# Folding the pool projection and scale into the pool-branch weight, with reordered weight units, load and cast schedules, and first-group setup

A Trainium2 kernel in raw Bass for eight cores, reviewed for correctness before it was run.

## The reference

~~~python
import math
import jax
import jax.numpy as jnp
from jax import lax
import numpy as np
D_MODEL = 1024
BATCH = 2
SEQ = 16384
DEPTH = 2
DEC_BATCH = 8
DEC_SEQ = 16
PAST_LEN = 1024
CHUNK = 64
WINDOW = 128
N_WIN_CHUNKS = WINDOW // CHUNK
HEAD_DIM = 64
N_Q_HEADS = 8
N_KV_HEADS = 2
GROUP = N_Q_HEADS // N_KV_HEADS
ATTN_WIDTH = N_Q_HEADS * HEAD_DIM
KV_WIDTH = N_KV_HEADS * HEAD_DIM
POOL_WINDOWS = (2, 4, 8, 16)
N_POOL_GROUPS = 4
POOL_WIDTH = 512
POOL_GROUP_DIM = POOL_WIDTH // N_POOL_GROUPS
POOL_MAXW = max(POOL_WINDOWS)
POOL_HIST = POOL_MAXW - 1
N_BRANCHES = 2
IN_WIDTH = ATTN_WIDTH + 2 * KV_WIDTH + POOL_WIDTH + N_BRANCHES * D_MODEL
D_FF = 2816
CONV_WIDTH = 3
CONV_HIST = CONV_WIDTH - 1
EPS = 1e-6
NEG_INF = -1e30
kernel_name = "hybrid_streaming_swa_pool_convffn_step"
def rms_norm(x, g):
    xf = x.astype(jnp.float32)
    y = xf * lax.rsqrt(jnp.mean(xf * xf, axis=-1, keepdims=True) + EPS)
    return (y * g.astype(jnp.float32)).astype(x.dtype)
def alibi_slopes():
    return jnp.asarray([2.0 ** (-8.0 * (h + 1) / N_Q_HEADS) for h in range(N_Q_HEADS)], dtype=jnp.float32)
def alibi_bias(rel):
    b = -alibi_slopes()[:, None, None] * jnp.abs(rel).astype(jnp.float32)[None]
    return b.reshape(N_KV_HEADS, GROUP, rel.shape[0], rel.shape[1])
def sink_softmax_apply(scores, sinks_b, v, eq):
    m = jnp.maximum(scores.max(-1), sinks_b)
    p = jnp.exp(scores - m[..., None])
    denom = p.sum(-1) + jnp.exp(sinks_b - m)
    p = p / denom[..., None]
    return jnp.einsum(eq, p.astype(v.dtype), v)
def swa_prompt(q, k, v, sinks):
    B, S = q.shape[0], q.shape[1]
    n_c = S // CHUNK
    kb_len = (N_WIN_CHUNKS + 1) * CHUNK
    qc = q.reshape(B, n_c, CHUNK, N_KV_HEADS, GROUP, HEAD_DIM)
    pad = ((0, 0), (WINDOW, 0), (0, 0), (0, 0))
    kp = jnp.pad(k, pad).reshape(B, n_c + N_WIN_CHUNKS, CHUNK, N_KV_HEADS, HEAD_DIM)
    vp = jnp.pad(v, pad).reshape(B, n_c + N_WIN_CHUNKS, CHUNK, N_KV_HEADS, HEAD_DIM)
    kb = jnp.concatenate([kp[:, j:j + n_c] for j in range(N_WIN_CHUNKS + 1)], axis=2)
    vb = jnp.concatenate([vp[:, j:j + n_c] for j in range(N_WIN_CHUNKS + 1)], axis=2)
    scores = jnp.einsum('bcqkgd,bcskd->bckgqs', qc, kb).astype(jnp.float32) * (HEAD_DIM ** -0.5)
    rel = WINDOW + jnp.arange(CHUNK)[:, None] - jnp.arange(kb_len)[None, :]
    key_pos = jnp.arange(n_c)[:, None] * CHUNK - WINDOW + jnp.arange(kb_len)[None, :]
    valid = key_pos >= 0
    scores = jnp.where(valid[None, :, None, None, None, :], scores + alibi_bias(rel), NEG_INF)
    sk = sinks.astype(jnp.float32).reshape(N_KV_HEADS, GROUP, 1)
    out = sink_softmax_apply(scores, sk, vb, 'bckgqs,bcskd->bcqkgd')
    return out.reshape(B, S, ATTN_WIDTH)
def swa_sample(q, k_new, v_new, cache_k, cache_v, sinks):
    B, T = q.shape[0], q.shape[1]
    kk = jnp.concatenate([cache_k, k_new.astype(cache_k.dtype)], axis=1)
    vv = jnp.concatenate([cache_v, v_new.astype(cache_v.dtype)], axis=1)
    qg = q.reshape(B, T, N_KV_HEADS, GROUP, HEAD_DIM)
    scores = jnp.einsum('btkgd,bskd->bkgts', qg, kk).astype(jnp.float32) * (HEAD_DIM ** -0.5)
    rel = WINDOW + jnp.arange(T)[:, None] - jnp.arange(WINDOW + T)[None, :]
    scores = scores + alibi_bias(rel)
    sk = sinks.astype(jnp.float32).reshape(N_KV_HEADS, GROUP, 1)
    out = sink_softmax_apply(scores, sk, vv, 'bkgts,bskd->btkgd')
    return out.reshape(B, T, ATTN_WIDTH), kk[:, -WINDOW:], vv[:, -WINDOW:]
def pool_mixer(p_ext, pos, w_pool, pool_scale):
    B, L, C = p_ext.shape
    T = L - POOL_HIST
    f = p_ext.astype(jnp.float32)
    cs = jnp.cumsum(f, axis=1)
    cs_pad = jnp.pad(cs, ((0, 0), (POOL_MAXW, 0), (0, 0)))
    means = []
    for g, w in enumerate(POOL_WINDOWS):
        lo, hi = g * POOL_GROUP_DIM, (g + 1) * POOL_GROUP_DIM
        win = cs[:, POOL_HIST:, lo:hi] - cs_pad[:, POOL_MAXW - w + POOL_HIST:POOL_MAXW - w + L, lo:hi]
        cnt = jnp.minimum(pos + 1, w).astype(jnp.float32)[None, :, None]
        means.append(win / cnt)
    d = (jnp.concatenate(means, axis=-1) - f[:, POOL_HIST:]).reshape(B, T, N_POOL_GROUPS, POOL_GROUP_DIM)
    y = jnp.einsum('btgc,gcd->btgd', d, w_pool.astype(jnp.float32)).reshape(B, T, C)
    y = y * pool_scale.astype(jnp.float32)
    return y.astype(p_ext.dtype)
def conv_ffn(xn, conv_hist, w_up, conv_w, conv_b, w_down):
    h = xn @ w_up
    T = h.shape[1]
    h_ext = jnp.concatenate([conv_hist.astype(h.dtype), h], axis=1)
    hc = conv_b
    for j in range(CONV_WIDTH):
        hc = hc + conv_w[j] * h_ext[:, j:j + T]
    gate, val = jnp.split(hc, 2, axis=-1)
    y = (jax.nn.gelu(gate, approximate=False) * val) @ w_down
    return y, h_ext[:, -CONV_HIST:]
def trunk_layer(x, pos, kv_cache, pool_hist, conv_hist, lp):
    B, T = x.shape[0], x.shape[1]
    xn = rms_norm(x, lp['norm_mix'])
    proj = xn @ lp['w_in']
    cuts = [ATTN_WIDTH, ATTN_WIDTH + KV_WIDTH, ATTN_WIDTH + 2 * KV_WIDTH, ATTN_WIDTH + 2 * KV_WIDTH + POOL_WIDTH]
    q, k, v, pin, gates = jnp.split(proj, cuts, axis=-1)
    q = rms_norm(q.reshape(B, T, N_Q_HEADS, HEAD_DIM), lp['q_norm'])
    k = rms_norm(k.reshape(B, T, N_KV_HEADS, HEAD_DIM), lp['k_norm'])
    v = v.reshape(B, T, N_KV_HEADS, HEAD_DIM)
    if kv_cache is None:
        a = swa_prompt(q, k, v, lp['sinks'])
        k_state, v_state = k[:, -WINDOW:], v[:, -WINDOW:]
    else:
        a, k_state, v_state = swa_sample(q, k, v, kv_cache[0], kv_cache[1], lp['sinks'])
    p_ext = jnp.concatenate([pool_hist.astype(pin.dtype), pin], axis=1)
    pl = pool_mixer(p_ext, pos, lp['w_pool'], lp['pool_scale'])
    pool_state = p_ext[:, -POOL_HIST:]
    ya = a @ lp['w_br_attn']
    yb = pl @ lp['w_br_pool']
    g = jax.nn.sigmoid(gates.reshape(B, T, N_BRANCHES, D_MODEL) + lp['gate_bias'])
    mix = (g[:, :, 0] * ya + g[:, :, 1] * yb) @ lp['w_out']
    x = x + mix
    y, conv_state = conv_ffn(rms_norm(x, lp['norm_ffn']), conv_hist, lp['w_up'], lp['conv_w'], lp['conv_b'], lp['w_down'])
    x = x + y
    return x, k_state, v_state, pool_state, conv_state
def setup_inputs(seed: int = 0) -> dict:
    key = jax.random.key(seed)
    ks = jax.random.split(key, 24)
    def nrm(k, shape, scale):
        return jax.random.normal(k, shape, jnp.float32) * scale
    return {
        'x_prompt': nrm(ks[0], (BATCH, SEQ, D_MODEL), 1.0),
        'x_sample': nrm(ks[1], (DEC_BATCH, DEC_SEQ, D_MODEL), 1.0),
        'cache_k': nrm(ks[2], (DEPTH, DEC_BATCH, WINDOW, N_KV_HEADS, HEAD_DIM), 1.0),
        'cache_v': nrm(ks[3], (DEPTH, DEC_BATCH, WINDOW, N_KV_HEADS, HEAD_DIM), 1.0),
        'state_pool': nrm(ks[4], (DEPTH, DEC_BATCH, POOL_HIST, POOL_WIDTH), 1.0),
        'state_conv': nrm(ks[5], (DEPTH, DEC_BATCH, CONV_HIST, 2 * D_FF), 1.0),
        'norm_mix': 1.0 + nrm(ks[6], (DEPTH, D_MODEL), 0.05),
        'w_in': nrm(ks[7], (DEPTH, D_MODEL, IN_WIDTH), D_MODEL ** -0.5),
        'q_norm': 1.0 + nrm(ks[8], (DEPTH, HEAD_DIM), 0.05),
        'k_norm': 1.0 + nrm(ks[9], (DEPTH, HEAD_DIM), 0.05),
        'sinks': nrm(ks[10], (DEPTH, N_Q_HEADS), 1.0),
        'w_pool': nrm(ks[11], (DEPTH, N_POOL_GROUPS, POOL_GROUP_DIM, POOL_GROUP_DIM), POOL_GROUP_DIM ** -0.5),
        'pool_scale': 1.0 + nrm(ks[12], (DEPTH, POOL_WIDTH), 0.05),
        'w_br_attn': nrm(ks[13], (DEPTH, ATTN_WIDTH, D_MODEL), ATTN_WIDTH ** -0.5),
        'w_br_pool': nrm(ks[14], (DEPTH, POOL_WIDTH, D_MODEL), POOL_WIDTH ** -0.5),
        'gate_bias': nrm(ks[15], (DEPTH, N_BRANCHES, D_MODEL), 0.01),
        'w_out': nrm(ks[16], (DEPTH, D_MODEL, D_MODEL), D_MODEL ** -0.5),
        'norm_ffn': 1.0 + nrm(ks[17], (DEPTH, D_MODEL), 0.05),
        'w_up': nrm(ks[18], (DEPTH, D_MODEL, 2 * D_FF), D_MODEL ** -0.5),
        'conv_w': nrm(ks[19], (DEPTH, CONV_WIDTH, 2 * D_FF), CONV_WIDTH ** -0.5),
        'conv_b': nrm(ks[20], (DEPTH, 2 * D_FF), 0.01),
        'w_down': nrm(ks[21], (DEPTH, D_FF, D_MODEL), D_FF ** -0.5),
    }
def reference(x_prompt, x_sample, cache_k, cache_v, state_pool, state_conv,
              norm_mix, w_in, q_norm, k_norm, sinks, w_pool, pool_scale,
              w_br_attn, w_br_pool, gate_bias, w_out, norm_ffn, w_up, conv_w, conv_b, w_down):
    B, S = x_prompt.shape[0], x_prompt.shape[1]
    DB, T = x_sample.shape[0], x_sample.shape[1]
    pos_p = jnp.arange(S)
    pos_s = PAST_LEN + jnp.arange(T)
    zero_pool = jnp.zeros((B, POOL_HIST, POOL_WIDTH), x_prompt.dtype)
    zero_conv = jnp.zeros((B, CONV_HIST, 2 * D_FF), x_prompt.dtype)
    xp, xs = x_prompt, x_sample
    kp_l, vp_l, pp_l, cp_l = [], [], [], []
    ks_l, vs_l, ps_l, cs_l = [], [], [], []
    for l in range(DEPTH):
        lp = {
            'norm_mix': norm_mix[l], 'w_in': w_in[l], 'q_norm': q_norm[l], 'k_norm': k_norm[l],
            'sinks': sinks[l], 'w_pool': w_pool[l], 'pool_scale': pool_scale[l],
            'w_br_attn': w_br_attn[l], 'w_br_pool': w_br_pool[l], 'gate_bias': gate_bias[l],
            'w_out': w_out[l], 'norm_ffn': norm_ffn[l], 'w_up': w_up[l], 'conv_w': conv_w[l],
            'conv_b': conv_b[l], 'w_down': w_down[l],
        }
        xp, kp, vp, pp, cp = trunk_layer(xp, pos_p, None, zero_pool, zero_conv, lp)
        xs, ks_, vs_, ps_, cs_ = trunk_layer(xs, pos_s, (cache_k[l], cache_v[l]), state_pool[l], state_conv[l], lp)
        kp_l.append(kp); vp_l.append(vp); pp_l.append(pp); cp_l.append(cp)
        ks_l.append(ks_); vs_l.append(vs_); ps_l.append(ps_); cs_l.append(cs_)
    k_prompt = jnp.stack(kp_l, axis=0)
    v_prompt = jnp.stack(vp_l, axis=0)
    pool_prompt = jnp.stack(pp_l, axis=0)
    conv_prompt = jnp.stack(cp_l, axis=0)
    k_sample = jnp.stack(ks_l, axis=0)
    v_sample = jnp.stack(vs_l, axis=0)
    pool_sample = jnp.stack(ps_l, axis=0)
    conv_sample = jnp.stack(cs_l, axis=0)
    return (xp, xs, k_prompt, v_prompt, pool_prompt, conv_prompt, k_sample, v_sample, pool_sample, conv_sample)
~~~

## The kernel before

This version passed the check below.

Parts that the change does not touch are left out, as marked.

~~~python
from contextlib import ExitStack
import numpy as np
import concourse.bass as bass
import concourse.mybir as mybir
from concourse.bass_utils import run_bass_kernel_spmd
F32 = mybir.dt.float32
BF16 = mybir.dt.bfloat16
ACTF = mybir.ActivationFunctionType
ALU = mybir.AluOpType
NCORES = 8
D = 1024
OWN_TILES = 32
HALO_TILES = 3
NPT = OWN_TILES + HALO_TILES
TS = 16
NSLOT = 6
UEL = 4096
NXS = 8
XW = 530
EPS = 1e-6
DFF = 2816
NCH = 44
UNITS_PER_LAYER = 28
PVL = 218
# ... lines 25 to 27 left out
class Sched:
    ENGS = ["pe", "act", "dve", "pool", "sp"]
    def __init__(self, nc, es, nsem=4):
# ... lines 31 to 36 left out
        for e in self.ENGS:
            self.eng_sems[e] = [es.enter_context(nc.semaphore(f"sem_{e}{i}")) for i in range(nsem)]
# ... lines 39 to 53 left out
    def dma(self, eng, fn, reads=(), writes=(), stream=None, is_output=False):
# ... lines 55 to 58 left out
        if stream not in self.stream_sem:
            self.stream_sem[stream] = self.es.enter_context(self.nc.semaphore(f"dsem_{stream}"))
# ... lines 61 to 66 left out
    def _analyze(self):
# ... lines 68 to 72 left out
        for op in self.ops:
# ... lines 74 to 101 left out
            K = dict(eng_K[op.eng])
# ... lines 103 to 139 left out
    def emit(self):
        eng_ops = self._analyze()
        nc = self.nc
        self.stats = {e: (len(eng_ops[e]), sum(len(o.waits) for o in eng_ops[e])) for e in self.ENGS}
        def run(eh, name):
            for op in eng_ops[name]:
                for Dp in op.waits:
                    eh.wait_ge(Dp.sig[0], Dp.sig[1])
                ins = op.fn(eh)
                if op.sig is not None:
                    ins.then_inc(op.sig[0], op.sig[2])
            if name == "sp":
                for s in sorted(self.out_streams):
                    eh.wait_ge(self.stream_sem[s], 16 * self.stream_cnt[s])
        with nc.Block() as block:
            @block.tensor
            def _(e):
                run(e, "pe")
            @block.scalar
            def _(e):
                run(e, "act")
            @block.vector
            def _(e):
                run(e, "dve")
            @block.gpsimd
            def _(e):
                run(e, "pool")
            @block.sync
            def _(e):
                run(e, "sp")
def unit_sizes():
    sz = [4096, 2560, 4096]
    sz += [4096] * 6
    sz += [4096, 4096]
    sz += [4096] * 11
    sz += [4096] * 5 + [2048]
    return sz
U_Q, U_KVP, U_PIN = 0, 1, 2
U_YB, U_G1 = 3, 4
U_YA, U_G0 = 6, 7
U_OUT = 9
U_UP = 11
U_DN = 22
def build_nc():
    nc = bass.Bass("TRN2", target_bir_lowering=False)
    def din(name, shape, dt=F32):
        return nc.dram_tensor(name, list(shape), dt, kind="ExternalInput").ap()
    def dout(name, shape, dt=F32):
        return nc.dram_tensor(name, list(shape), dt, kind="ExternalOutput").ap()
    xp = din("xp", [NPT * 128, D])
    xsm = din("xsm", [TS, D])
    wun = din("wun", [2 * UNITS_PER_LAYER, 128, UEL])
    pvec = din("pvec", [128, 2 * PVL])
    biasA_d = din("biasA", [128, 8, 128])
    biasB_d = din("biasB", [128, 8, 128])
    tcur_d = din("tcur", [128, 4, 128])
    tprev_d = din("tprev", [128, 4, 128])
    tfirst_d = din("tfirst", [128, 4, 128])
    bones_d = din("bones", [128, 128])
    ident_d = din("ident", [128, 128])
    hv_d = din("hv", [128, 2])
    ckT_d = din("ckT", [2, 128, 128])
    cv_d = din("cv", [2, 128, 128])
    sph_d = din("sph", [2, 128, 512])
    scT_d = din("scT", [2, 128, NCH, 2])
    cktm_d = din("cktm", [2, 128, 128])
    yp_o = dout("yp", [OWN_TILES * 128, D])
    ys_o = dout("ys", [TS, D])
    kTo_o = dout("kTo", [2, 128, 128])
    vo_o = dout("vo", [2, 128, 128])
    po_o = dout("po", [2, 128, 512])
    co_o = dout("co", [2, 128, NCH, 2])
    kTs_o = dout("kTs", [2, 128, TS])
    kcp_o = dout("kcp", [2, 128 - TS, 128])
    vs_o = dout("vs", [2, 128, 128])
    ps_o = dout("pso", [2, TS, 512])
    cs_o = dout("cso", [2, 128, NCH, 2])
    xmid = nc.dram_tensor("xmid", [NPT * 128 + TS, D], F32, kind="Internal").ap()
    wsc = nc.dram_tensor("wsc", [2 * UNITS_PER_LAYER, 128, UEL], BF16, kind="Internal").ap()
    USZ = unit_sizes()
    es = ExitStack()
    with es:
        def sb(name, shape, dt):
            return es.enter_context(nc.sbuf_tensor(name, list(shape), dt))
        S = Sched(nc, es)
        xsl = [sb(f"xsl{i}", [128, D], F32) for i in range(NXS)]
        xh = [sb(f"xh{i}", [128, D], BF16) for i in range(4)]
        ssq = sb("ssq", [128, 4], F32)
        srs = sb("srs", [128, 4], F32)
# ... lines 229 to 232 left out
        kcar = [sb(f"kcar{i}", [128, 128], BF16) for i in range(2)]
        kcache = [sb(f"kcache{l}", [128, 128], BF16) for l in range(2)]
        sq = [sb(f"sq{i}", [128, 512], BF16) for i in range(2)]
        srt = [sb(f"srt{i}", [128, 512], F32) for i in range(2)]
        Vw = sb("Vw", [128, 4, 128], BF16)
        Vcar = [sb(f"Vcar{i}", [128, 128], BF16) for i in range(2)]
        Vcache = [sb(f"Vcache{l}", [128, 128], BF16) for l in range(2)]
        one64 = sb("one64", [128, 64], BF16)
        hv64 = sb("hv64", [128, 64], BF16)
        pinw = sb("pinw", [128, 4, 512], BF16)
        pincar = [sb(f"pincar{i}", [128, 512], BF16) for i in range(2)]
        pinhist = [sb(f"pinhist{l}", [128, 512], BF16) for l in range(2)]
        dT = sb("dT", [128, 4, 512], BF16)
        plT = sb("plT", [128, 4, 512], BF16)
        PT = [sb(f"PT{i}", [128, 2, 2, 4, 128], BF16) for i in range(4)]
        aT = sb("aT", [128, 4, 512], BF16)
        s0b = sb("s0b", [128, 512], F32)
        s1b = sb("s1b", [128, 512], F32)
        mixT = sb("mixT", [128, 8, 512], BF16)
        mixF = mixT[:].rearrange("p k t -> p (k t)").bitcast(F32)
        rden = [mixF[:, i * 512:(i + 1) * 512] for i in range(4)]
        rdr = [[f"mixT{2 * i}", f"mixT{2 * i + 1}"] for i in range(4)]
        ug = [sb(f"ug{i}", [128, 512], F32) for i in range(2)]
# ... lines 256 to 259 left out
        ctmp = sb("ctmp", [128, NCH], F32)
        pv = sb("pv", [128, 2 * PVL], F32)
        esink = sb("esink", [128, 8], F32)
        epst = sb("epst", [128, 1], F32)
# ... lines 264 to 281 left out
        psb = [es.enter_context(nc.psum_tensor(f"psb{i}", [128, 512], F32)) for i in range(8)]
        pstate = {"i": 0}
        held = set()
        def pbank():
            i = min((b for b in range(8) if b not in held), key=lambda b: S.touch.get(f"ps{b}", -1 - (8 - b)))
            S.touch[f"ps{i}"] = len(S.ops)
            pstate["i"] = (pstate["i"] + 1) % 8
            return i
        def pvc(l, off, n=1):
            return pv[:, l * PVL + off: l * PVL + off + n]
        OFF_G = [0, 8]; OFF_GB = [16, 24]; OFF_PS = 32
        OFF_CW = [36, 80, 124]; OFF_CB = 168; OFF_GQ = 212; OFF_GK = 213; OFF_SK = 214
        def const_load(nm, dst, src):
            S.dma("pool", lambda e, dst=dst, src=src: e.dma_start(out=dst[:], in_=src), writes=[nm], stream="c_" + nm[:5] + nm[-1])
        def bias_stage(X):
            return actF[:, X * 1024:(X + 1) * 1024], t1r[2 * X] + t1r[2 * X + 1]
        def bias_load():
            for X, src in enumerate((biasA_d, biasB_d)):
                stg, rr = bias_stage(X)
                S.dma("sp", lambda e, stg=stg, src=src: e.dma_start(out=stg, in_=src.rearrange("p h q -> p (h q)")),
                      writes=rr, stream=f"ebst{X}")
        def late_setup():
          for (nm, dst, src) in (("tcur", tcur, tcur_d), ("tprev", tprev, tprev_d), ("tfirst", tfirst, tfirst_d)):
              const_load(nm, dst, src)
          for l in range(2):
            S.dma("pool", lambda e, l=l: e.dma_start(out=kcache[l][:], in_=ckT_d[l]), writes=[f"kcache{l}"], stream="c_kc")
            S.dma("pool", lambda e, l=l: e.dma_start(out=Vcache[l][:], in_=cv_d[l]), writes=[f"Vcache{l}"], stream="c_vc")
            S.dma("pool", lambda e, l=l: e.dma_start(out=pinhist[l][:], in_=sph_d[l]), writes=[f"pinhist{l}"], stream="c_ph")
            S.dma("sp", lambda e, l=l: e.dma_start(out=hist[("s", l)][:], in_=scT_d[l]), writes=[f"hists{l}"], stream=f"setuph{l}")
            S.op("pool", lambda e, l=l: e.memset(hist[("p", l)][:], 0.0), writes=[f"histp{l}"])
        def state_copies():
          for l in range(2):
            S.dma("sp", lambda e, l=l: e.dma_start(out=vs_o[l, 0:128 - TS, :], in_=cv_d[l, TS:128]),
                  stream=f"st_v{l}", is_output=True)
            S.dma("sp", lambda e, l=l: e.dma_start(out=kcp_o[l], in_=cktm_d[l, TS:128, :]),
                  stream=f"st_k{l}", is_output=True)
        def small_setup():
            S.op("dve", lambda e: e.tensor_copy(out=hv64[:], in_=hvt[:, 0:1].to_broadcast([128, 64])), reads=["hvt"], writes=["hv64"])
            for X, eb in enumerate((ebA, ebB)):
                stg, rr = bias_stage(X)
                S.op("act", lambda e, stg=stg, eb=eb: e.activation(out=eb[:].rearrange("p h q -> p (h q)"), in_=stg, func=ACTF.Exp),
                     reads=rr, writes=[f"eb{X}"])
            for l in range(2):
                S.op("act", lambda e, l=l: e.activation(out=esink[:, l * 4:(l + 1) * 4], in_=pvc(l, OFF_SK, 4), func=ACTF.Exp),
                     reads=["pv"], writes=["esink"])
        groups = []
        HB = (66, 2)
        for l in range(2):
            nh = HB[l]
            hr = l + 1
            hdr = [dict(kind="m", n=TS + nh, nh=nh, hrow=hr, halo=False, first=False, last=False)]
            own = [dict(kind="p", n=128, row=r, halo=(r < HALO_TILES), first=(r == HALO_TILES), last=(r == NPT - 1))
                   for r in range(hr + 1, NPT)]
            nl = 3 if l == 0 else 2
# ... lines 336 to 340 left out
            for gi, take in enumerate(takes):
# ... lines 342 to 353 left out
                else:
                    grp["segs"] = [(0, c, "p")]
                groups.append(grp)
        useq = [(grp["idx"], grp["l"], u) for grp in groups for u in range(UNITS_PER_LAYER)]
        wst = {"next": 0, "cast": 0}
        pendw = {}
        NCAST = 4
        def issue_cast():
            u, part = divmod(wst["cast"], 4)
            if u >= UNITS_PER_LAYER:
                return
            gu = UNITS_PER_LAYER + u
            n = USZ[u]
            ps = slice(part * 32, part * 32 + 32)
            S.dma("pool", lambda e: e.dma_start(out=wsc[gu, ps, 0:n], in_=wun[gu, ps, 0:n]),
                  writes=[f"wsc{gu}_{part}"], stream=f"wc{wst['cast'] % NCAST}")
            wst["cast"] += 1
        def issue_load():
            i = wst["next"]
            if i >= len(useq):
                return
            wst["next"] = i + 1
            g, l, u = useq[i]
            slot = i % NSLOT
            gu = l * UNITS_PER_LAYER + u
            n = USZ[u]
            if l == 0 and g <= u % 3:
                S.dma("pool", lambda e: e.dma_start(out=wslot[slot][:, 0:n], in_=wun[gu, :, 0:n]),
                      writes=[f"ws{slot}"], stream=f"wp{slot}")
                if g == u % 3:
                    pendw[i] = lambda: S.dma("sp", lambda e: e.dma_start(out=wsc[gu, :, 0:n], in_=wslot[slot][:, 0:n]),
                          reads=[f"ws{slot}"], writes=[f"wsc{gu}"], stream=f"ww{slot}")
            else:
                S.dma("sp", lambda e: e.dma_start(out=wslot[slot][:, 0:n], in_=wsc[gu, :, 0:n]),
                      reads=[f"wsc{gu}"] if l == 0 else [f"wsc{gu}_{p}" for p in range(4)], writes=[f"ws{slot}"], stream=f"ws{slot}")
            if l == 0 and g >= 3 and i % 4 != 3:
                issue_cast()
        ucur = {"i": 0}
        class WU:
            def __init__(self):
                self.base = ucur["i"]
                self.nd = 0
                self.fin = set()
            def get(self, u):
                i = self.base + u
                if i in pendw:
                    pendw.pop(i)()
                slot = i % NSLOT
                return wslot[slot], f"ws{slot}"
            def done(self, u):
                self.fin.add(u)
                while self.nd in self.fin:
                    self.nd += 1
                    issue_load()
        def xs_of(t):
            return xsl[t["slot"]], f"x{t['slot']}"
        occ = {s: [] for s in range(NXS)}
        for grp in groups:
            for t in (grp["kv"] + grp["tiles"] if grp["l"] == 0 else grp["kv"] + grp["tiles"]):
                occ[t["slot"]].append(t)
        xfree = []
        def load_next(s, *parts):
# ... lines 416 to 419 left out
            l = t["l"]
            def ld(p0, n, src, rd, k):
                S.dma("sp", lambda e: e.dma_start(out=xt[p0:p0 + n, :], in_=src), reads=rd, writes=[xr],
                      stream=xr if k == 0 else xr + "b")
# ... lines 424 to 502 left out
        def stage_B(l, grp, W):
            N = grp["N"]
# ... lines 505 to 621 left out
            dn = lambda i: attn_den(l, tiles[i], i, i) if i < ns else None
            ao = lambda i: attn_out(l, tiles[i], i, i) if i < ns else None
            ev = []
            e1 = lambda m: ev.append(stage_E1(l, grp, W, m))
# ... lines 626 to 628 left out
            kvt = [lambda t=t: kv_tile(t) for t in grp["kv"]]
            if grp["lead"]:
                kv_k()
                if l == 0:
                    for f in kvt:
                        f()
                    kvt = []
                    for ti, t in enumerate(tiles):
                        norm_post(l, 0, t, ti)
            k_job()
            q_job(0)
            q_job(1)
            for f in kvt:
                f()
            tj(0)
            q_job(2)
            q_job(3)
            tj(1)
            k_state_out()
            tj(2)
            m0 = sc(0)
            tj(3)
            m0()
            W.done(U_PIN)
            m1 = sc(1)
            pool_toep(l, grp, ns - 1)
            m1()
            m2 = sc(2)
            pool_proj(l, grp, W)
            m2()
            dn(0)
            e1(0)
            sc(3)()
            dn(1)
            e1(1)
            dn(2)
            dn(3)
            e1(2)
# ... lines 667 to 673 left out
            for m in range(8):
                stage_E2(l, grp, W, m)
        def cstart(l, grp):
            return 0
        def subs_of(l, t):
            one, hv = (one64, "one64"), (hv64, "hv64")
            car = [((kcar[i][:], f"kcar{i}"), (Vcar[i][:], f"Vcar{i}"), (pincar[i][:], f"pincar{i}")) for i in range(2)]
            w, col, n = t["wslot"], t["col"], t["n"]
            def own(w, c, nk):
                return ((kTw[:, c:c + nk], "kTw"), (Vw[0:nk, w, :], f"Vw{w}"), (pinw[0:nk, w, :], f"pinw{w}"))
# ... lines 684 to 693 left out
            else:
                prev = own(w - 1, col - 128, 128)
            hp = t["halo"] or t["first"]
            return [dict(o=0, n=n, nk=n, qo=0, prev=prev, cur=own(w, col, n), op=hv if hp else one,
                         oc=hv if t["halo"] else one, first=t["first"])]
        def pool_toep(l, grp, ti):
            t = grp["tiles"][ti]
            n = t["n"]
            cs = slice(t["col"], t["col"] + n)
            bk = pbank()
            pv4 = psb[bk][:].rearrange("p (g t) -> p g t", g=4)
            for s_ in subs_of(l, t):
                (pp, ppr), (pc, pcr) = s_["prev"][2], s_["cur"][2]
                nk = s_["nk"]
                oo = slice(s_["o"], s_["o"] + s_["n"])
                qq = slice(s_["qo"], s_["qo"] + s_["n"])
                tc_tab, tcr = (tfirst, "tfirst") if s_["first"] else (tcur, "tcur")
                for g in range(4):
                    S.op("pe", lambda e, g=g, pp=pp, pv4=pv4, oo=oo, qq=qq: e.matmul(
                        out=pv4[:, g, oo], lhsT=pp[:, g * 128:(g + 1) * 128], rhs=tprev[:, g, qq], start=True, stop=False),
                         reads=[ppr, "tprev"], writes=[f"ps{bk}"])
                    S.op("pe", lambda e, g=g, pc=pc, nk=nk, tc_tab=tc_tab, pv4=pv4, oo=oo, qq=qq: e.matmul(
                        out=pv4[:, g, oo], lhsT=pc[0:nk, g * 128:(g + 1) * 128], rhs=tc_tab[0:nk, g, qq], start=False, stop=True),
                         reads=[pcr, tcr], writes=[f"ps{bk}"])
            S.op("dve", lambda e, n=n, cs=cs, pv4=pv4: e.tensor_copy(out=dT[:, :, cs], in_=pv4[:, :, 0:n]),
                 reads=[f"ps{bk}"], writes=[f"dT{ti}"])
        def pool_proj(l, grp, W):
            N = grp["N"]
            C0 = cstart(l, grp)
            wp, wpr = W.get(U_KVP)
            dres = [f"dT{ti}" for ti, t_ in enumerate(grp["tiles"]) if t_["col"] >= C0]
            for g in range(4):
                bk = pbank()
                S.op("pe", lambda e, g=g, bk=bk: e.matmul(out=psb[bk][:, C0:N], lhsT=wp[:, 2048 + g * 128:2048 + (g + 1) * 128], rhs=dT[:, g, C0:N],
                                                          start=True, stop=True),
                     reads=[wpr] + dres, writes=[f"ps{bk}"])
                S.op("dve", lambda e, g=g, bk=bk: e.tensor_scalar(out=plT[:, g, C0:N], in0=psb[bk][:, C0:N], scalar1=pvc(l, OFF_PS + g, 1),
                                                                  scalar2=None, op0=ALU.mult),
                     reads=[f"ps{bk}", "pv"], writes=[f"plT{g}"])
            W.done(U_KVP)
        def attn_scores(l, t, pbi):
            late = []
            for s_ in subs_of(l, t):
                n = s_["n"]
                cs = slice(t["col"] + s_["o"], t["col"] + s_["o"] + n)
                oo = slice(s_["o"], s_["o"] + n)
                qq = slice(s_["qo"], s_["qo"] + n)
                (kp, kpr), (kc, kcr) = s_["prev"][0], s_["cur"][0]
                for X, (kx, kxr, nk, eb) in enumerate(((kp, kpr, 128, ebA), (kc, kcr, s_["nk"], ebB))):
                    Svs = []
                    for g in range(2):
                        bk = pbank()
                        Sv = psb[bk][0:nk, 0:4 * n].rearrange("p (h q) -> p h q", h=4)
                        Svs.append((bk, Sv))
                        gs = slice(64 * g, 64 * g + 64)
                        S.op("pe", lambda e, Sv=Sv, gs=gs, kx=kx, nk=nk, cs=cs: e.matmul(
                            out=Sv, lhsT=kx[gs, 0:nk], rhs=qT[gs, :, cs], start=True, stop=True),
                            reads=[kxr] + [f"qT{j}" for j in range(4)], writes=[f"ps{bk}"])
                    for g in range(2):
# ... lines 753 to 756 left out
                    pa = PT[pbi][0:nk, X].rearrange("p g h q -> p (g h) q")[:, :, oo]
                    late.append(lambda pa=pa, eb=eb, nk=nk, qq=qq, X=X: S.op("dve", lambda e: e.tensor_tensor(
                        out=pa, in0=pa, in1=eb[0:nk, :, qq], op=ALU.mult),
                        reads=[f"PT{pbi}_{X}0", f"PT{pbi}_{X}1", f"eb{X}"], writes=[f"PT{pbi}_{X}0", f"PT{pbi}_{X}1"]))
# ... lines 761 to 781 left out
        def attn_out(l, t, ti, pbi):
# ... lines 783 to 786 left out
            for s_ in subs_of(l, t):
                oo = slice(s_["o"], s_["o"] + s_["n"])
                for X, (lt, ltr) in enumerate((s_["prev"][1], s_["cur"][1])):
                    nk = 128 if X == 0 else s_["nk"]
                    for g in range(2):
                        gs = slice(64 * g, 64 * g + 64)
                        S.op("pe", lambda e, gs=gs, lt=lt, nk=nk, X=X, g=g, oo=oo: e.matmul(
                            out=Ov[gs, :, oo], lhsT=lt[0:nk, gs], rhs=PT[pbi][0:nk, X, g, :, oo], start=(X == 0), stop=(X == 1)),
                            reads=[f"PT{pbi}_{X}{g}", ltr], writes=[f"ps{bO}"])
            S.op("dve", lambda e: e.tensor_tensor(
                out=aT[:, :, cs], in0=Ov[:, :, 0:n], in1=rden[pbi][:, 0:4 * n].rearrange("p (h q) -> p h q", h=4), op=ALU.mult),
                reads=[f"ps{bO}"] + rdr[pbi], writes=[f"aT{ti}"])
        def stage_E1(l, grp, W, m):
            N = grp["N"]
            C0 = cstart(l, grp)
            xres = [f"xnT{ti}" for ti, t_ in enumerate(grp["tiles"]) if t_["col"] >= C0]
            wg, wgr = W.get(U_G1 + m // 4)
            wb, wbr = W.get(U_YB)
            wgv = wg[:].rearrange("p (k c) -> p k c", k=8)
            wbv = wb[:].rearrange("p (k c) -> p k c", k=4)
            bG, bY = pbank(), pbank()
            mi = m % 4
            for k in range(8):
                S.op("pe", lambda e, k=k: e.matmul(
                    out=psb[bG][:, C0:N], lhsT=wgv[:, k, mi * 128:(mi + 1) * 128],
                    rhs=xnT[:, k, C0:N], start=(k == 0), stop=(k == 7)),
                    reads=[wgr] + xres, writes=[f"ps{bG}"])
            for k in range(4):
                S.op("pe", lambda e, k=k: e.matmul(out=psb[bY][:, C0:N], lhsT=wbv[:, k, m * 128:(m + 1) * 128],
                                                   rhs=plT[:, k, C0:N], start=(k == 0), stop=(k == 3)),
                     reads=[wbr] + [f"plT{g}" for g in range(4)], writes=[f"ps{bY}"])
            held.update((bG, bY))
            def evict():
                held.difference_update((bG, bY))
                sx, sxr = (s0b, "s0b") if m % 2 else (s1b, "s1b")
                S.op("act", lambda e: e.activation(out=sx[:, C0:N], in_=psb[bG][:, C0:N], func=ACTF.Sigmoid,
                                                   bias=pvc(l, OFF_GB[1] + m, 1), scale=1.0),
                     reads=[f"ps{bG}", "pv"], writes=[sxr])
                S.op("dve", lambda e: e.tensor_tensor(out=t1v[m][:, C0:N], in0=psb[bY][:, C0:N], in1=sx[:, C0:N], op=ALU.mult),
                     reads=[f"ps{bY}", sxr], writes=t1r[m])
            if mi == 3:
                W.done(U_G1 + m // 4)
            if m == 7:
                W.done(U_YB)
            return evict
        def stage_E2(l, grp, W, m):
            N = grp["N"]
            C0 = cstart(l, grp)
            xres = [f"xnT{ti}" for ti, t_ in enumerate(grp["tiles"]) if t_["col"] >= C0]
            ares = [f"aT{ti}" for ti, t_ in enumerate(grp["tiles"]) if t_["col"] >= C0]
            wg, wgr = W.get(U_G0 + m // 4)
            wb, wbr = W.get(U_YA)
            wgv = wg[:].rearrange("p (k c) -> p k c", k=8)
            wbv = wb[:].rearrange("p (k c) -> p k c", k=4)
            bG, bY = pbank(), pbank()
            mi = m % 4
            for k in range(8):
# ... lines 844 to 910 left out
        def stage_G(l, grp, W):
            N = grp["N"]
# ... lines 913 to 999 left out
        def stage_H(l, grp, W):
# ... lines 1001 to 1008 left out
            for hi, (k0, k1) in enumerate(halves):
                for ti, t in enumerate(grp["tiles"]):
# ... lines 1011 to 1022 left out
                    if hi == 1:
                        xt, xr = xs_of(t)
                        if t["kind"] == "m":
                            if l == 0:
                                r1 = t["hrow"] * 128 + 128
                                S.dma("sp", lambda e, xt=xt, r1=r1, nh=t["nh"], n=n: e.dma_start(out=xmid[r1 - nh:r1, :], in_=xt[TS:n, :]),
                                      reads=[xr], writes=[f"xm{t['hrow']}"], stream=xr)
                                S.dma("sp", lambda e, xt=xt: e.dma_start(out=xmid[NPT * 128:NPT * 128 + TS, :], in_=xt[0:TS, :]),
                                      reads=[xr], writes=["xms"], stream=xr + "b")
                            else:
                                S.dma("sp", lambda e, xt=xt: e.dma_start(out=ys_o, in_=xt[0:TS, :]), reads=[xr], stream=xr, is_output=True)
                        elif l == 0:
                            r = t["row"]
                            S.dma("sp", lambda e, xt=xt, r=r: e.dma_start(out=xmid[r * 128:r * 128 + 128, :], in_=xt[:, :]),
                                  reads=[xr], writes=[f"xm{r}"], stream=xr)
                        else:
                            o = (t["row"] - HALO_TILES) * 128
                            S.dma("sp", lambda e, xt=xt, o=o: e.dma_start(out=yp_o[o:o + 128, :], in_=xt[:, :]),
                                  reads=[xr], stream=xr, is_output=True)
                        xfree.append(t["slot"])
                for u in range(3):
                    W.done(U_DN + hi * 3 + u)
                if hi == 0 and nxt is not None:
                    for ti2, t2 in enumerate(nxt["tiles"]):
                        norm_post(nxt["l"], 0, t2, ti2)
                    for t2 in nxt["kv"]:
                        if t2["i"] == 1:
                            norm_pre(nxt["l"], 0, t2, None)
                            xfree.append(t2["slot"])
                        norm_post(nxt["l"], 0, t2, None)
        def carry(l, grp):
            t = grp["tiles"][-1]
            w, c = t["wslot"], t["col"]
            S.op("pool", lambda e: e.tensor_copy(out=kcar[0][:], in_=kTw[:, c:c + 128]),
                 reads=["kTw"], writes=["kcar0"])
            S.op("pool", lambda e: e.tensor_copy(out=Vcar[0][:], in_=Vw[:, w]), reads=[f"Vw{w}"], writes=["Vcar0"])
            S.op("pool", lambda e: e.tensor_copy(out=pincar[0][:], in_=pinw[:, w, :]), reads=[f"pinw{w}"], writes=["pincar0"])
        for s in (4, 5):
            load_next(s)
        S.dma("sp", lambda e: e.dma_start(out=pv[:], in_=pvec), writes=["pv"], stream="setup0")
        S.dma("sp", lambda e: e.dma_start(out=hvt[:], in_=hv_d), writes=["hvt"], stream="setup1")
        load_next(0, 0)
        for s in (1, 2, 3):
            load_next(s)
        load_next(0, 0, 1)
        bias_load()
        S.op("pool", lambda e: e.memset(epst[:], EPS), writes=["epst"])
        for (nm, dst, src) in (("ident", ident, ident_d), ("bones", bones, bones_d)):
            const_load(nm, dst, src)
        for _ in range(3):
            issue_load()
        S.op("pool", lambda e: e.memset(one64[:], 1.0), writes=["one64"])
        late_setup()
        for _ in range(3, NSLOT):
            issue_load()
        lead = groups[0]
        for t in lead["kv"]:
            norm_pre(0, 0, t, None)
            norm_post(0, 0, t, None)
            xfree.append(t["slot"])
        for ti, t in enumerate(lead["tiles"]):
            norm_pre(0, 0, t, ti)
        small_setup()
        for grp in groups:
            S.epoch = grp["idx"] // 2
            l = grp["l"]
            W = WU()
            stage_B(l, grp, W)
            carry(l, grp)
            for s in xfree:
                load_next(s)
            xfree.clear()
            if grp["idx"] == 0:
                for s in (6, 7):
                    load_next(s)
            if grp["idx"] == 2:
                state_copies()
            stage_F(l, grp, W)
            stage_G(l, grp, W)
            stage_H(l, grp, W)
            ucur["i"] += UNITS_PER_LAYER
        S.emit()
        build_nc.stats = S.stats
    return nc
def _fm(a, k):
    C = a.shape[1]
    return np.ascontiguousarray(a.reshape(k, 128, C).transpose(1, 0, 2)).reshape(128, k * C)
QPERM = np.concatenate([np.arange(h * 64, (h + 1) * 64) for hh in range(4) for h in (hh, 4 + hh)])
def _pack_units(w_in, w_pool, w_br_attn, w_br_pool, w_out, w_up, w_down):
    out = np.zeros((2 * UNITS_PER_LAYER, 128, UEL), np.float32)
    for l in range(2):
        b = l * UNITS_PER_LAYER
        wi = w_in[l]
        out[b + U_Q] = _fm(wi[:, 0:512][:, QPERM], 8)
        out[b + U_KVP, :, 0:2048] = _fm(wi[:, 512:768], 8)
        out[b + U_KVP, :, 2048:2560] = np.ascontiguousarray(w_pool[l].transpose(1, 0, 2)).reshape(128, 512)
        out[b + U_PIN] = _fm(wi[:, 768:1280], 8)
        out[b + U_YA] = _fm(w_br_attn[l][QPERM], 4)
        out[b + U_YB] = _fm(w_br_pool[l], 4)
        for i in range(2):
            out[b + U_G0 + i] = _fm(wi[:, 1280 + i * 512:1280 + (i + 1) * 512], 8)
            out[b + U_G1 + i] = _fm(wi[:, 2304 + i * 512:2304 + (i + 1) * 512], 8)
        out[b + U_OUT] = _fm(w_out[l][:, 0:512], 8)
        out[b + U_OUT + 1] = _fm(w_out[l][:, 512:1024], 8)
        for f in range(11):
# ... lines 1128 to 1135 left out
def _pack_vec(norm_mix, norm_ffn, gate_bias, pool_scale, conv_w, conv_b, q_norm, k_norm, sinks):
    pvt = np.zeros((128, 2 * PVL), np.float32)
    for l in range(2):
        b = l * PVL
        pvt[:, b + 0:b + 8] = norm_mix[l].reshape(8, 128).T
        pvt[:, b + 8:b + 16] = norm_ffn[l].reshape(8, 128).T
        pvt[:, b + 16:b + 24] = gate_bias[l, 0].reshape(8, 128).T
        pvt[:, b + 24:b + 32] = gate_bias[l, 1].reshape(8, 128).T
        pvt[:, b + 32:b + 36] = pool_scale[l].reshape(4, 128).T
# ... lines 1145 to 1152 left out
def _const_tables():
# ... lines 1154 to 1156 left out
    NEG = np.float32(-1e30)
# ... lines 1158 to 1170 left out
    t = np.arange(128)[None, :]
    for g, w in enumerate(wins):
        inwin = (s <= t) & (s > t - w)
        tcur[:, g, :] = np.where(inwin, 1.0 / w, 0.0) - (s == t)
# ... lines 1175 to 1183 left out
    a = np.full((128, 2), v, np.float32)
    a[0:TS, 1] = 1.0
    return a
_NC_CACHE = {}
def kernel(x_prompt, x_sample, cache_k, cache_v, state_pool, state_conv,
           norm_mix, w_in, q_norm, k_norm, sinks, w_pool, pool_scale,
           w_br_attn, w_br_pool, gate_bias, w_out, norm_ffn, w_up, conv_w, conv_b, w_down):
    f = lambda a: np.asarray(a, dtype=np.float32)
    x_prompt, x_sample, cache_k, cache_v, state_pool, state_conv = map(f, (x_prompt, x_sample, cache_k, cache_v, state_pool, state_conv))
    wun = _pack_units(f(w_in), f(w_pool), f(w_br_attn), f(w_br_pool), f(w_out), f(w_up), f(w_down))
    pvt = _pack_vec(f(norm_mix), f(norm_ffn), f(gate_bias), f(pool_scale), f(conv_w), f(conv_b), f(q_norm), f(k_norm), f(sinks))
    biasA, biasB, tcur, tprev, tfirst, bones, ident = _const_tables()
    B, SEQ = x_prompt.shape[0], x_prompt.shape[1]
    per = SEQ // 4
    in_maps = []
    for c in range(NCORES):
        b, qt = c // 4, c % 4
        start = qt * per
        xp = np.zeros((NPT * 128, D), np.float32)
        if qt > 0:
            xp[0:384] = x_prompt[b, start - 384:start]
        xp[384:] = x_prompt[b, start:start + per]
        ckT = np.ascontiguousarray(cache_k[:, c].transpose(0, 2, 3, 1)).reshape(2, 128, 128)
        sph = np.zeros((2, 128, 512), np.float32)
        sph[:, 113:128] = state_pool[:, c]
        scT = np.ascontiguousarray(state_conv[:, c].reshape(2, 2, NCH, 128).transpose(0, 3, 2, 1))
        in_maps.append({
            "xp": xp, "xsm": np.ascontiguousarray(x_sample[c]), "wun": wun, "pvec": pvt,
            "biasA": biasA, "biasB": biasB, "tcur": tcur, "tprev": tprev,
            "tfirst": tfirst if qt == 0 else tcur, "bones": bones, "ident": ident,
            "hv": _hv(0.0 if qt == 0 else 1.0),
            "ckT": ckT, "cktm": np.ascontiguousarray(cache_k[:, c].reshape(2, 128, 128)), "cv": np.ascontiguousarray(cache_v[:, c]).reshape(2, 128, 128), "sph": sph, "scT": scT,
        })
    if "nc" not in _NC_CACHE:
        _NC_CACHE["nc"] = build_nc()
    nc = _NC_CACHE["nc"]
    res = run_bass_kernel_spmd(nc, in_maps, core_ids=list(range(NCORES)))
    R = res.results
# ... lines 1222 to 1226 left out
    def kfix(a):
        return np.ascontiguousarray(a.reshape(2, 2, 64, -1).transpose(0, 3, 1, 2))
    def cfix(a):
        return np.ascontiguousarray(a.transpose(0, 3, 2, 1)).reshape(2, 2, NCH * 128)
    lastc = [3, 7]
    k_prompt = np.stack([kfix(R[c]["kTo"]) for c in lastc], 1)
    v_prompt = np.stack([R[c]["vo"].reshape(2, 128, 2, 64) for c in lastc], 1)
    pool_prompt = np.stack([R[c]["po"][:, 113:128] for c in lastc], 1)
    conv_prompt = np.stack([cfix(R[c]["co"]) for c in lastc], 1)
# ... lines 1236 to 1242 left out
~~~

## The change

The pool mixer's projection and scale are linear, as is the branch matmul after them, so they can be merged into one weight per layer. The lead group of each layer scales a transposed `w_pool`, multiplies it into the `U_YB` unit inside its weight slot, and stores the result in `wyb`. Later groups load that folded unit, and `stage_E1` multiplies it directly with `dT`, which removes `pool_proj` and `plT`. The change also puts the K/V and pool-input units first, spreads the first-use fp32 loads over four groups, retimes the layer-1 casts, splits three constant streams by layer, and moves the small setup beside the first attention scores.

~~~diff
--- before.py
+++ after.py
@@ -167,15 +167,15 @@
             @block.sync
             def _(e):
                 run(e, "sp")
 def unit_sizes():
-    sz = [4096, 2560, 4096]
+    sz = [2048, 4096, 4096]
     sz += [4096] * 6
     sz += [4096, 4096]
     sz += [4096] * 11
     sz += [4096] * 5 + [2048]
     return sz
-U_Q, U_KVP, U_PIN = 0, 1, 2
+U_KVP, U_PIN, U_Q = 0, 1, 2
 U_YB, U_G1 = 3, 4
 U_YA, U_G0 = 6, 7
 U_OUT = 9
 U_UP = 11
@@ -187,8 +187,9 @@
     def dout(name, shape, dt=F32):
         return nc.dram_tensor(name, list(shape), dt, kind="ExternalOutput").ap()
     xp = din("xp", [NPT * 128, D])
     xsm = din("xsm", [TS, D])
+    wpt = din("wpt", [2, 128, 512])
     wun = din("wun", [2 * UNITS_PER_LAYER, 128, UEL])
     pvec = din("pvec", [128, 2 * PVL])
     biasA_d = din("biasA", [128, 8, 128])
     biasB_d = din("biasB", [128, 8, 128])
@@ -215,8 +216,9 @@
     ps_o = dout("pso", [2, TS, 512])
     cs_o = dout("cso", [2, 128, NCH, 2])
     xmid = nc.dram_tensor("xmid", [NPT * 128 + TS, D], F32, kind="Internal").ap()
     wsc = nc.dram_tensor("wsc", [2 * UNITS_PER_LAYER, 128, UEL], BF16, kind="Internal").ap()
+    wyb = nc.dram_tensor("wyb", [2, 128, UEL], BF16, kind="Internal").ap()
     USZ = unit_sizes()
     es = ExitStack()
     with es:
         def sb(name, shape, dt):
@@ -242,9 +244,9 @@
         pinw = sb("pinw", [128, 4, 512], BF16)
         pincar = [sb(f"pincar{i}", [128, 512], BF16) for i in range(2)]
         pinhist = [sb(f"pinhist{l}", [128, 512], BF16) for l in range(2)]
         dT = sb("dT", [128, 4, 512], BF16)
-        plT = sb("plT", [128, 4, 512], BF16)
+        wps = sb("wps", [128, 512], BF16)
         PT = [sb(f"PT{i}", [128, 2, 2, 4, 128], BF16) for i in range(4)]
         aT = sb("aT", [128, 4, 512], BF16)
         s0b = sb("s0b", [128, 512], F32)
         s1b = sb("s1b", [128, 512], F32)
@@ -303,11 +305,11 @@
         def late_setup():
           for (nm, dst, src) in (("tcur", tcur, tcur_d), ("tprev", tprev, tprev_d), ("tfirst", tfirst, tfirst_d)):
               const_load(nm, dst, src)
           for l in range(2):
-            S.dma("pool", lambda e, l=l: e.dma_start(out=kcache[l][:], in_=ckT_d[l]), writes=[f"kcache{l}"], stream="c_kc")
-            S.dma("pool", lambda e, l=l: e.dma_start(out=Vcache[l][:], in_=cv_d[l]), writes=[f"Vcache{l}"], stream="c_vc")
-            S.dma("pool", lambda e, l=l: e.dma_start(out=pinhist[l][:], in_=sph_d[l]), writes=[f"pinhist{l}"], stream="c_ph")
+            S.dma("pool", lambda e, l=l: e.dma_start(out=kcache[l][:], in_=ckT_d[l]), writes=[f"kcache{l}"], stream=f"c_kc{l}")
+            S.dma("pool", lambda e, l=l: e.dma_start(out=Vcache[l][:], in_=cv_d[l]), writes=[f"Vcache{l}"], stream=f"c_vc{l}")
+            S.dma("pool", lambda e, l=l: e.dma_start(out=pinhist[l][:], in_=sph_d[l]), writes=[f"pinhist{l}"], stream=f"c_ph{l}")
             S.dma("sp", lambda e, l=l: e.dma_start(out=hist[("s", l)][:], in_=scT_d[l]), writes=[f"hists{l}"], stream=f"setuph{l}")
             S.op("pool", lambda e, l=l: e.memset(hist[("p", l)][:], 0.0), writes=[f"histp{l}"])
         def state_copies():
           for l in range(2):
@@ -376,18 +378,23 @@
             g, l, u = useq[i]
             slot = i % NSLOT
             gu = l * UNITS_PER_LAYER + u
             n = USZ[u]
-            if l == 0 and g <= u % 3:
+            wi = 0 if u == U_YB else u % 4
+            if l == 0 and g <= wi:
                 S.dma("pool", lambda e: e.dma_start(out=wslot[slot][:, 0:n], in_=wun[gu, :, 0:n]),
                       writes=[f"ws{slot}"], stream=f"wp{slot}")
-                if g == u % 3:
+                if g == wi and u != U_YB:
                     pendw[i] = lambda: S.dma("sp", lambda e: e.dma_start(out=wsc[gu, :, 0:n], in_=wslot[slot][:, 0:n]),
-                          reads=[f"ws{slot}"], writes=[f"wsc{gu}"], stream=f"ww{slot}")
+                                             reads=[f"ws{slot}"], writes=[f"wsc{gu}"], stream=f"ww{slot}")
             else:
-                S.dma("sp", lambda e: e.dma_start(out=wslot[slot][:, 0:n], in_=wsc[gu, :, 0:n]),
-                      reads=[f"wsc{gu}"] if l == 0 else [f"wsc{gu}_{p}" for p in range(4)], writes=[f"ws{slot}"], stream=f"ws{slot}")
-            if l == 0 and g >= 3 and i % 4 != 3:
+                if u == U_YB and not groups[g]["lead"]:
+                    src, rd = wyb[l], [f"wyb{l}"]
+                else:
+                    src, rd = wsc[gu], ([f"wsc{gu}"] if l == 0 else [f"wsc{gu}_{p}" for p in range(4)])
+                S.dma("sp", lambda e: e.dma_start(out=wslot[slot][:, 0:n], in_=src[:, 0:n]),
+                      reads=rd, writes=[f"ws{slot}"], stream=f"ws{slot}")
+            if l == 0 and g >= 4 and i % 8 != 7:
                 issue_cast()
         ucur = {"i": 0}
         class WU:
             def __init__(self):
@@ -644,18 +651,22 @@
             q_job(2)
             q_job(3)
             tj(1)
             k_state_out()
+            if grp["idx"] == 0:
+                small_setup()
             tj(2)
             m0 = sc(0)
             tj(3)
             m0()
+            W.done(U_KVP)
             W.done(U_PIN)
             m1 = sc(1)
             pool_toep(l, grp, ns - 1)
             m1()
             m2 = sc(2)
-            pool_proj(l, grp, W)
+            if grp["lead"]:
+                pool_fold(l, W)
             m2()
             dn(0)
             e1(0)
             sc(3)()
@@ -716,22 +727,26 @@
                         out=pv4[:, g, oo], lhsT=pc[0:nk, g * 128:(g + 1) * 128], rhs=tc_tab[0:nk, g, qq], start=False, stop=True),
                          reads=[pcr, tcr], writes=[f"ps{bk}"])
             S.op("dve", lambda e, n=n, cs=cs, pv4=pv4: e.tensor_copy(out=dT[:, :, cs], in_=pv4[:, :, 0:n]),
                  reads=[f"ps{bk}"], writes=[f"dT{ti}"])
-        def pool_proj(l, grp, W):
-            N = grp["N"]
-            C0 = cstart(l, grp)
-            wp, wpr = W.get(U_KVP)
-            dres = [f"dT{ti}" for ti, t_ in enumerate(grp["tiles"]) if t_["col"] >= C0]
+        def pool_fold(l, W):
+            wb, wbr = W.get(U_YB)
+            wbv = wb[:].rearrange("p (k c) -> p k c", k=4)
             for g in range(4):
-                bk = pbank()
-                S.op("pe", lambda e, g=g, bk=bk: e.matmul(out=psb[bk][:, C0:N], lhsT=wp[:, 2048 + g * 128:2048 + (g + 1) * 128], rhs=dT[:, g, C0:N],
-                                                          start=True, stop=True),
-                     reads=[wpr] + dres, writes=[f"ps{bk}"])
-                S.op("dve", lambda e, g=g, bk=bk: e.tensor_scalar(out=plT[:, g, C0:N], in0=psb[bk][:, C0:N], scalar1=pvc(l, OFF_PS + g, 1),
-                                                                  scalar2=None, op0=ALU.mult),
-                     reads=[f"ps{bk}", "pv"], writes=[f"plT{g}"])
-            W.done(U_KVP)
+                S.op("dve", lambda e, g=g: e.tensor_scalar(out=wps[:, g * 128:(g + 1) * 128], in0=s0b[:, g * 128:(g + 1) * 128],
+                                                           scalar1=pvc(l, OFF_PS + g, 1), scalar2=None, op0=ALU.mult),
+                     reads=["s0b", "pv"], writes=["wps"])
+            for h in range(2):
+                cs = slice(h * 512, h * 512 + 512)
+                bks = [pbank() for _ in range(4)]
+                for g in range(4):
+                    S.op("pe", lambda e, g=g, cs=cs, bk=bks[g]: e.matmul(out=psb[bk][:, 0:512], lhsT=wps[:, g * 128:(g + 1) * 128],
+                                                                         rhs=wbv[:, g, cs], start=True, stop=True),
+                         reads=["wps", wbr], writes=[f"ps{bks[g]}"])
+                for g in range(4):
+                    S.op("dve", lambda e, g=g, cs=cs, bk=bks[g]: e.tensor_copy(out=wbv[:, g, cs], in_=psb[bk][:, 0:512]),
+                         reads=[f"ps{bks[g]}"], writes=[wbr])
+            S.dma("sp", lambda e: e.dma_start(out=wyb[l], in_=wb[:]), reads=[wbr], writes=[f"wyb{l}"], stream=f"wyb{l}")
         def attn_scores(l, t, pbi):
             late = []
             for s_ in subs_of(l, t):
                 n = s_["n"]
@@ -812,10 +827,10 @@
                     rhs=xnT[:, k, C0:N], start=(k == 0), stop=(k == 7)),
                     reads=[wgr] + xres, writes=[f"ps{bG}"])
             for k in range(4):
                 S.op("pe", lambda e, k=k: e.matmul(out=psb[bY][:, C0:N], lhsT=wbv[:, k, m * 128:(m + 1) * 128],
-                                                   rhs=plT[:, k, C0:N], start=(k == 0), stop=(k == 3)),
-                     reads=[wbr] + [f"plT{g}" for g in range(4)], writes=[f"ps{bY}"])
+                                                   rhs=dT[:, k, C0:N], start=(k == 0), stop=(k == 3)),
+                     reads=[wbr] + [f"dT{ti}" for ti in range(len(grp["tiles"]))], writes=[f"ps{bY}"])
             held.update((bG, bY))
             def evict():
                 held.difference_update((bG, bY))
                 sx, sxr = (s0b, "s0b") if m % 2 else (s1b, "s1b")
@@ -1049,8 +1064,10 @@
                         if t2["i"] == 1:
                             norm_pre(nxt["l"], 0, t2, None)
                             xfree.append(t2["slot"])
                         norm_post(nxt["l"], 0, t2, None)
+        def pool_load(l):
+            S.dma("sp", lambda e: e.dma_start(out=s0b[:], in_=wpt[l]), writes=["s0b"], stream="wpt")
         def carry(l, grp):
             t = grp["tiles"][-1]
             w, c = t["wslot"], t["col"]
             S.op("pool", lambda e: e.tensor_copy(out=kcar[0][:], in_=kTw[:, c:c + 128]),
@@ -1065,8 +1082,9 @@
         for s in (1, 2, 3):
             load_next(s)
         load_next(0, 0, 1)
         bias_load()
+        pool_load(0)
         S.op("pool", lambda e: e.memset(epst[:], EPS), writes=["epst"])
         for (nm, dst, src) in (("ident", ident, ident_d), ("bones", bones, bones_d)):
             const_load(nm, dst, src)
         for _ in range(3):
@@ -1081,9 +1099,8 @@
             norm_post(0, 0, t, None)
             xfree.append(t["slot"])
         for ti, t in enumerate(lead["tiles"]):
             norm_pre(0, 0, t, ti)
-        small_setup()
         for grp in groups:
             S.epoch = grp["idx"] // 2
             l = grp["l"]
             W = WU()
@@ -1098,8 +1115,10 @@
             if grp["idx"] == 2:
                 state_copies()
             stage_F(l, grp, W)
             stage_G(l, grp, W)
+            if l == 0 and groups[grp["idx"] + 1]["l"] == 1:
+                pool_load(1)
             stage_H(l, grp, W)
             ucur["i"] += UNITS_PER_LAYER
         S.emit()
         build_nc.stats = S.stats
@@ -1114,9 +1133,8 @@
         b = l * UNITS_PER_LAYER
         wi = w_in[l]
         out[b + U_Q] = _fm(wi[:, 0:512][:, QPERM], 8)
         out[b + U_KVP, :, 0:2048] = _fm(wi[:, 512:768], 8)
-        out[b + U_KVP, :, 2048:2560] = np.ascontiguousarray(w_pool[l].transpose(1, 0, 2)).reshape(128, 512)
         out[b + U_PIN] = _fm(wi[:, 768:1280], 8)
         out[b + U_YA] = _fm(w_br_attn[l][QPERM], 4)
         out[b + U_YB] = _fm(w_br_pool[l], 4)
         for i in range(2):
@@ -1189,8 +1207,9 @@
            norm_mix, w_in, q_norm, k_norm, sinks, w_pool, pool_scale,
            w_br_attn, w_br_pool, gate_bias, w_out, norm_ffn, w_up, conv_w, conv_b, w_down):
     f = lambda a: np.asarray(a, dtype=np.float32)
     x_prompt, x_sample, cache_k, cache_v, state_pool, state_conv = map(f, (x_prompt, x_sample, cache_k, cache_v, state_pool, state_conv))
+    wpt = np.ascontiguousarray(f(w_pool).transpose(0, 3, 1, 2)).reshape(2, 128, 512)
     wun = _pack_units(f(w_in), f(w_pool), f(w_br_attn), f(w_br_pool), f(w_out), f(w_up), f(w_down))
     pvt = _pack_vec(f(norm_mix), f(norm_ffn), f(gate_bias), f(pool_scale), f(conv_w), f(conv_b), f(q_norm), f(k_norm), f(sinks))
     biasA, biasB, tcur, tprev, tfirst, bones, ident = _const_tables()
     B, SEQ = x_prompt.shape[0], x_prompt.shape[1]
@@ -1207,9 +1226,9 @@
         sph = np.zeros((2, 128, 512), np.float32)
         sph[:, 113:128] = state_pool[:, c]
         scT = np.ascontiguousarray(state_conv[:, c].reshape(2, 2, NCH, 128).transpose(0, 3, 2, 1))
         in_maps.append({
-            "xp": xp, "xsm": np.ascontiguousarray(x_sample[c]), "wun": wun, "pvec": pvt,
+            "xp": xp, "xsm": np.ascontiguousarray(x_sample[c]), "wun": wun, "wpt": wpt, "pvec": pvt,
             "biasA": biasA, "biasB": biasB, "tcur": tcur, "tprev": tprev,
             "tfirst": tfirst if qt == 0 else tcur, "bones": bones, "ident": ident,
             "hv": _hv(0.0 if qt == 0 else 1.0),
             "ckT": ckT, "cktm": np.ascontiguousarray(cache_k[:, c].reshape(2, 128, 128)), "cv": np.ascontiguousarray(cache_v[:, c]).reshape(2, 128, 128), "sph": sph, "scT": scT,
~~~

## The check

The check is the build for the chip, then a run in the instruction-level simulator with its race detector on. The run must end, and the outputs must be finite and agree with the reference within bounds. The ways it can end:

A. it passes
B. a data race: two accesses to the same memory (SBUF, PSUM or DRAM) that nothing orders, a PSUM bank conflict among them
C. a semaphore race: a wait that different increments can meet, or an increment or clear that is not ordered with a wait and can change what the wait sees
D. deadlock or hang: instructions wait on each other for ever, whether the build finds the cycle, the simulator stops, or the run times out
E. NaN or inf turns up in an output or on the way
F. wrong values: finite, but they differ from the reference by more than the check allows
G. a read of memory that was never written or still holds another tile's data, or an access out of bounds
H. the build refuses the kernel: no space, an operand or instruction that the hardware rules do not allow, or a check of the builder such as low-precision accumulation
I. the chip stops the program with an error

## The review, before the run

**Fold algebra and layout.** `wpt` is `transpose(0, 3, 1, 2)` of (l, g, c, d), so `s0b[d, g*128+c]` holds w_pool[g, c, d]. `pvc(l, OFF_PS + g, 1)` holds the scale of channel d on partition d. With `lhsT=wps`, `out[c, n]` is the sum over d of w_pool[c, d]·scale[d]·w_br_pool[d, n]. Feeding `dT[:, k, C0:N]`, with channel c on partitions, is then correct. Both versions round to bf16 about equally often.

**In-place rewrite of the slot.** For each half, four matmuls read `wbv[:, g, cs]` into four banks, then four DVE copies write the slot. The first copy has a WAR on the PE reads of `wbr`, so it waits for the fourth matmul. The second half's matmuls and `stage_E1` wait for the copies through `wbr`. The store to `wyb[l]` reads `wbr`, so the slot's next load waits for both the store and E1. Four consecutive `pbank()` calls return distinct banks, because each stamps its pick with the newest touch.

**`wyb` in DRAM.** The first non-lead load of `U_YB` is index 31 for layer 0. It is issued when unit 25 of group 0 is done, after the fold, and carries `reads=["wyb0"]`. Layer 1's lead group reads the cast `wsc[31]`; its later groups read `wyb[1]`. `wsc[3]` is never written and, with `wi = 0`, never read.

**First-use loads.** For other layer-0 units, groups 0 to `u % 4` load from `wun`, and the `W.get` in group `u % 4` stores `wsc`. The next group's load of that unit is issued only six units ahead, so the store precedes it in program order.

**Cast count.** Layer 1 needs 28·4 = 112 casts. The old rule gave 21 per group from group 3, so a passing version needs at least nine layer-0 groups. The tile counts also give nine. Now loads 112 to 251 give 140 − 17 = 123 calls, and the last needed cast falls near index 240, before the first layer-1 load at 252.

**Unit order.** `unit_sizes` starts 2048, 4096, 4096, matching KVP, PIN, Q. `W.done(U_KVP)` now follows `tj(3)`, beside the existing `W.done(U_PIN)`. `pool_proj`, the former last visible reader of `U_KVP`, is gone. `nd` passes 0 to 2 before E2 needs units 6 to 8.

**`dT`.** E1 lists every `dT{ti}`, so the next group's first DVE write waits for all E1 reads, even though column ranges differ between groups. All columns up to N are written, as before.

**`s0b`.** `pool_load(0)` fills it before the lead norms, and the first visible writer is the odd-m evict in E1, after the fold. `pool_load(1)` comes after stage G. The DMA names `s0b`, so its order against the sigmoid writes and DVE reads is tracked. The remaining risk is an unseen use of `s0b` in stage H or early stage B, which would be wrong data rather than a race.

**`small_setup`.** It precedes `sc(0)`, the first visible use of `eb`; `esink` and `hv64` belong to the denominators, which come later. The bias staging in `actF` must now survive `kv_k`, the `kv_tile` jobs, `k_job`, `q_job`, `tj(0)`, `tj(1)` and `k_state_out`. The visible scratch for those jobs is separate (`sq`, `srt`), and the visible `t1v` writer is E1. `norm_pre` and `norm_post` already ran over live staging in the old version.

**Semaphores, deadlock, space.** Dependencies follow program order, so no cycle appears. `wyb0` and `wyb1` are used once each. The second use of `wpt` follows readers that waited for the first. SBUF shrinks by 3 KiB per partition. The fp32 load and bf16 store on `sp` do not cast.

**Least trusted place:** the longer life of staged data in `actF` and `s0b` across code that is not shown.

Chances: A 81%, B 4%, C 2%, D 1%, E 1%, F 7%, G 2%, H 2%, I 0%.

Forecast: A

## The result

The version passed the check. It also gave the right result on a Trainium2 chip.

## Which parts matter

Each of these was run through the same check:

- the change without its part at lines 380 to 652 (from `if l == 0 and g <= u % 3:`) of the kernel before: read memory that it had not written, or went out of bounds ("RuntimeError: Attempt to read data for sbuf tensor ebA_s (id: 71) accessed memory that's uninitialized")

## Why

**What the runs decide.** The full change passed the simulator check and gave the right result on a Trainium2 chip. One run left out the part at lines 380 to 652. It stopped with "Attempt to read data for sbuf tensor ebA_s (id: 71) accessed memory that's uninitialized".

**The moved setup.** The change deletes the `small_setup()` call before the group loop. The only call left is `if grp["idx"] == 0: small_setup()` in `stage_B`, which lies inside the part left out. Without it nothing in the code shown writes `ebA`, `ebB`, `esink` or `hv64`, and the late multiply of `attn_scores` reads `eb[0:nk, :, qq]`.

With the part in place the call comes before `m0 = sc(0)`, and the reads are tracked through `eb{X}`. The bias staging in `actF` now has to live until after `k_state_out()`. The correct result shows that nothing overwrote it. A call placed after `m0()` would have let the first multiply read `ebA` unwritten (not run).

**The fold.** `wps` holds `w_pool` with output channel d on partitions, scaled by `pvc(l, OFF_PS + g, 1)`. As `lhsT` against `wbv[:, g, cs]` it sums over d and leaves input channel c on partitions, which matches `dT` in `stage_E1`. A `wpt` packed with c on partitions would have the same shape and give finite wrong numbers (not run).

**The rewrite in place.** All four matmuls of a half are listed before the first copy back, and both name `wbr`. The copies therefore follow the reads, and E1 and the `wyb` store follow the copies. The fold takes eight bank picks between `sc(2)` and `m2()`. The late work visible in `attn_scores` touches only `PT` and `eb` in SBUF, and the bank writes are tracked by `ps{bk}`.

**Which group loads which weight.** `wi = 0 if u == U_YB else u % 4` makes group 0 the only one to load raw `U_YB` from `wun`. Load 31, the next `U_YB`, is issued when unit 25 is done, after the fold has recorded its write of `wyb0`. With plain `u % 4`, groups 1 to 3 would multiply `dT` by the unfolded weight, and values would be wrong (not run).

For other layer-0 units, the store to `wsc` is issued at `W.get` in group `u % 4`. The next load of that unit is issued when the load six indices earlier is done, which is 22 indices after that unit, so the store comes first in program order.

**The cast count.** Layer 1 needs 28·4 = 112 casts. With nine layer-0 groups, loads 112 to 251 make 140 chances, and `i % 8 != 7` drops 17, leaving 123. The 112th falls at load 238, before load 252, the first of layer 1. Keeping `i % 4 != 3` with `g >= 4` would give 105, so part of unit 26 and all of unit 27 would never be written before layer 1 reads them (not run).

**`s0b` as staging.** `pool_load` names `s0b` as its write and the fold names it as its read. `pool_load(0)` is issued before the lead norms, and the odd-m evictions that overwrite `s0b` come after the fold. `pool_load(1)` comes after `stage_G` of the last layer-0 group, and the pass shows that nothing disturbs it before the layer-1 fold.

**Not settled.** The run with a part left out stopped at `ebA`, so it says nothing of the load rule, the cast rule or the early `W.done(U_KVP)`, which lie in the same part. No run isolates the split streams `c_kc{l}`, `c_vc{l}` and `c_ph{l}`: they were part of the run that passed, and the older shared ones had also passed.

## On a chip

One simulated run shows one timing. On silicon the DMA engines finish independently and a PSUM collision gives an error status or wrong data; the DMA and PSUM pages of the Trainium skill state this. Here the version also gave the right result on a Trainium2 chip, which closes the question for what was run there but not for every timing.

## The review in hindsight

The forecast was right. The deciding steps were the ones worked out with numbers or names. The cast count was taken from the load indices ("140 − 17 = 123 calls"), and the in-place rewrite was closed through `wbr` ("waits for the fourth matmul"). The first `U_YB` load from `wyb` was placed at index 31, after the fold.

The line on `small_setup` ("It precedes `sc(0)`, the first visible use of `eb`") named the dependence that the run with a part left out exposed. It did not add that the call in `stage_B` is now the only one, which the deleted line before the group loop shows.

One step is thin. "Dependencies follow program order, so no cycle appears" is asserted without following the queues. It also does not mention that the fold takes eight bank picks between `sc(2)` and `m2()`, where `pool_proj` took four. The visible late work there reads no PSUM, so nothing hung on it.

## What to carry to other kernels

When a setup call is moved, check that one call is left, that it comes before the first reader in program order, and that its staged input survives until then; the run that left out the new call, together with the rest of its part, failed with a read of unwritten memory. When a weight is folded in place and cached, list for each group whether it loads the raw or the folded copy, and check that the write of the folded copy is recorded before the first load of it. When a prefetch or cast schedule is thinned, count the calls against the number needed and find the index of the last needed one.
